# A change to a kernel

A Trainium2 kernel in raw Bass. Each change is traced through the code before it is run; then its result is given, and at the end why.

## The inputs

From the reference program:

~~~python
D_MODEL = 1024
BATCH = 1
SEQ = 512
DEPTH = 1
CHUNK = 64
D_MIX = D_MODEL
ATTN_HEADS = 8
ATTN_KV_HEADS = 2
HEAD_DIM = 64
ATTN_GROUP = ATTN_HEADS // ATTN_KV_HEADS
WINDOW = 128
WIN_CHUNKS = WINDOW // CHUNK
BAND = (WIN_CHUNKS + 1) * CHUNK
D_ATTN = ATTN_HEADS * HEAD_DIM
D_KV = ATTN_KV_HEADS * HEAD_DIM
POOL_WINDOWS = (2, 4, 8, 16)
POOL_GROUPS = len(POOL_WINDOWS)
D_POOL = D_MIX - D_ATTN
POOL_GROUP_DIM = D_POOL // POOL_GROUPS
D_IN = D_ATTN + 2 * D_KV + D_POOL
REL_BUCKETS = 32
REL_MAX_DIST = 128
PEER_KEYS = 128
PEER_EXPERTS = PEER_KEYS * PEER_KEYS
PEER_HEADS = 8
PEER_TOPK = 16
PEER_QDIM = 256
PEER_HALF = PEER_QDIM // 2
PEER_TOKEN_BLOCK = 128
EPS = 1e-6
NEG_INF = -1e30
DEPTH_2 = 2
GRID_W = 64
CTX_LEN = 256
N_MIXERS = 4
NORM_EPS = 1e-6
ROPE_THETA = 10000.0
BLOCK = 128
NEG_INF_2 = -1e30
DIFF_HEADS = D_MODEL // (2 * HEAD_DIM)
DIFF_V_DIM = 2 * HEAD_DIM
DIFF_QK_WIDTH = 2 * DIFF_HEADS * HEAD_DIM
DIFF_V_WIDTH = DIFF_HEADS * DIFF_V_DIM
def setup_inputs(seed=0):
    out = dict(first_inputs(seed))
    for name, value in second_inputs(seed + 1).items():
        if name != "x":
            out[name + "_2"] = value
    return out
def setup_inputs(seed=0):
    import zlib
    import numpy as np
    out = dict(_drawn_inputs(seed))
    spreads = {}
    factors = {'norm1_g': 4.196,
     'q_norm_g': 8.0,
     'k_norm_g': 8.0,
     'attn_sinks': 8.0,
     'pool_scale': 4.859,
     'norm2_g': 49.881,
     'norm2_2': 10.149,
     'diff_q_norm_2': 8.0,
     'diff_k_norm_2': 8.0,
     'diff_lam_q1_2': 64.0,
     'diff_lam_k1_2': 64.0,
     'diff_lam_q2_2': 200.0,
     'diff_lam_k2_2': 8.0,
     'diff_subln_2': 40.296,
     'rel_bias': 3.129,
     'sc_w_in_2': 3.597,
     'sc_conv_w_2': 3.606,
     'sc_w_out_2': 3.606}
    for name, (base, spread) in spreads.items():
        noise = np.random.default_rng([zlib.crc32(name.encode()), seed]).standard_normal(out[name].shape)
        drawn = base * np.exp(spread * noise) if base else spread * noise
        out[name] = jnp.asarray(drawn.astype(out[name].dtype))
    for name, factor in factors.items():
        out[name] = (out[name] * factor).astype(out[name].dtype)
    return out
~~~

## The kernel

This version passes the check below. Parts that the changes do not touch are left out, as marked.

~~~python
from contextlib import ExitStack
import numpy as np
import concourse.bass as bass
from concourse import mybir
F32 = mybir.dt.float32
F32R = mybir.dt.float32r
I32 = mybir.dt.int32
U32 = mybir.dt.uint32
ACT = mybir.ActivationFunctionType
ALU = mybir.AluOpType
AX_X = mybir.AxisListType.X
P = 128
D = 1024
DC = D // P
T = 512
TT = T // P
TC = 256
# ... lines 18 to 27 left out
PEER_HEADS = 8
TOPK = 16
SLOTS = PEER_HEADS * TOPK
# ... lines 31 to 36 left out
U_WQ = U_WOUT + DC
U_PEER = U_WQ + 2 * PEER_HEADS
GROUP = P // 2
GROUPS = P // GROUP
U_VALUES = U_PEER + P
U_DIFF = U_PEER + 2 * P
# ... lines 43 to 49 left out
RING = 8
# ... lines 51 to 81 stand in the diff
    for name, width in widths:
# ... lines 83 to 85 left out
PAR, N_PAR = columns([("norm1", 8), ("norm2", 8), ("qg", 1), ("kg", 1), ("pool_scale", 4), ("sinks", 8),
                      ("n1", 16), ("n2", 16), ("dq", 1), ("dk", 1), ("subln", 1), ("ada_b", 96),
# ... lines 88 to 98 stand in the diff
        size = (nc.sbuf_bytes_remaining - 128) // 64 * 64
        base = (nc.sbuf_base + 63) // 64 * 64
        ctx.enter_context(nc.sbuf_tensor("arena", [P, size // 4], F32, align_bytes=64))
        def at(name, off, shape, dt=F32):
            assert off + int(np.prod(shape[1:])) * 4 <= size, (name, off, size)
            return nc.alloc_sbuf_tensor_at(name, shape, dt, offset=base + int(off))
        sems = {}
        def sem(name):
            if name not in sems:
                sems[name] = ctx.enter_context(nc.semaphore(name))
            return sems[name]
# ... lines 110 to 112 left out
        stage = at("stage", 64 * KB, [P, 2, BUNCH, T])
        X = 80 * KB
        x = at("x", X, [P, DC, T])
        R0 = X + 16 * KB
        hn_hi = at("hn_hi", R0, [P, DC, T], F32R)
        hn_lo = at("hn_lo", R0 + 16 * KB, [P, DC, T], F32R)
        R1 = R0 + 32 * KB
        mix_hi = at("mix_hi", R1, [P, DC, T], F32R)
        mix_lo = at("mix_lo", R1 + 16 * KB, [P, DC, T], F32R)
        R2 = R1 + 32 * KB
        END = (size - 4 * (N_PAR + N_CON + 192 + 128)) // 64 * 64 - 64
# ... lines 124 to 127 left out
        NT = END // 64 * 64 - 12 * KB
# ... lines 129 to 167 left out
        expert = at("expert", R2 + 23 * KB + 512, [P, SLOTS])
        same = at("same", R2 + 12 * KB, [P, TOPK, SLOTS])
        turned = at("turned", R2 + 24 * KB, [P, DC, 32])
        pick_c = at("pick_c", R2 + 26 * KB, [P, 2, 32])
# ... lines 172 to 188 stand in the diff
        gel = at("gel", R2 + 16 * KB, [P, 2, T])
# ... lines 190 to 197 stand in the diff
        cn_hi = at("cn_hi", 72 * KB, [P, DC, TC], F32R)
        cn_lo = at("cn_lo", 64 * KB, [P, DC, TC], F32R)
# ... lines 200 to 216 left out
        ps = ctx.enter_context(nc.psum_tensor("ps", [P, 8, 512], F32))
# ... lines 218 to 220 left out
        def cc(name, a=0, n=None):
            o, w = CON[name]
            return con[:, o + a:o + a + (w - a if n is None else n)]
        ident, blocks, ones, rot, iota = (cc(n) for n in ("ident", "blocks", "ones", "rot", "iota"))
# ... lines 225 to 230 left out
        NORMS = [(x, T, pc("norm1"), None, hn_hi, hn_lo),
# ... lines 232 to 238 left out
        WHOLE = {0: 0, 3: 1, 2: 2, 5: 3}
        SEAM = {1: 0, 4: 1, 6: 2}
        HALVES = (slice(0, T // 2), slice(T // 2, T))
# ... lines 242 to 254 left out
        value_lo_ready = sem("value_lo_ready")
        mine_at = sem("mine_at")
# ... lines 257 to 267 stand in the diff
        sq_added = sem("sq_added")
        mean_ready = sem("mean_ready")
# ... lines 270 to 278 left out
        half_nrm, half_hi, half_ready = sem("half_nrm"), sem("half_hi"), sem("half_ready")
# ... lines 280 to 292 left out
        tk_done = sem("tk_done")
        sc_ready = sem("sc_ready")
        subk_in = sem("subk_in")
        gel_done = sem("gel_done")
        p_ready = sem("p_ready")
        y_full = sem("y_full")
        ada_used = sem("ada_used")
        ada_summed = sem("ada_summed")
# ... lines 301 to 322 left out
        std_ready = sem("std_ready")
# ... lines 324 to 339 left out
        x_spilled = sem("x_spilled")
        x_back = sem("x_back")
        cs_in = sem("cs_in")
        ctx_in_sem = sem("ctx_in_sem")
# ... lines 344 to 350 stand in the diff
        lam_s = sem("lam_s")
# ... lines 352 to 357 left out
        a_stored = [sem("a_stored0"), sem("a_stored1")]
        a_loaded = [sem("a_loaded0"), sem("a_loaded1")]
        p_hi_ready = sem("p_hi_ready")
        ada_landed = [sem(f"ada_landed{k}") for k in range(ADA_SLOTS)]
# ... lines 362 to 369 left out
        def _(sp):
            def load_unit(u, per=0, i=None, of=None):
# ... lines 372 to 379 left out
                sp.dma_start(raw[:, s], src).then_inc(landed[s], 16)
# ... lines 381 to 388 left out
                    load_unit(u)
# ... lines 390 to 397 stand in the diff
            sp.dma_start(poolw[:, :, :], pool_w).then_inc(con2_in, 16)
            load_range(RING, U_WIN + 15)
            sp.wait_ge(rel_stored, 16)
# ... lines 401 to 403 left out
            sp.wait_ge(zero_made, 1)
# ... lines 405 to 409 left out
            def load_ada(m):
                if m >= ADA_SLOTS:
                    sp.wait_ge(ada_used, m - ADA_SLOTS + 1)
# ... lines 413 to 425 stand in the diff
            sp.wait_ge(a_stored[0], 16 * (P // BUNCH // 2))
            sp.dma_start(cT[:, :, :], ctx_in).then_inc(ctx_in_sem, 16)
# ... lines 428 to 431 left out
            for c in range(DC):
                sp.wait_ge(x_done, X_ALL - DC + c + 1)
                sp.dma_start(out[:, c], x[:, c]).then_inc(out_stored, 16)
            sp.wait_ge(out_stored, 16 * DC)
        @block.gpsimd
        def _(pool):
            def low_part(u, per=0, i=None):
                pool.wait_ge(hi_ready, u + 1 if i is None else i * per + (u + 1))
                for part in range(4):
                    cols = slice(part * (D // 4), (part + 1) * (D // 4))
                    last = nc.gpsimd.tensor_tensor(lo[:, u % RING, cols], raw[:, u % RING, cols],
                                                   hi[:, u % RING, cols].bitcast(F32), ALU.subtract)
                last.then_inc(lo_ready, 1)
# ... lines 445 to 455 left out
            def pick(k):
                pool.indirect_dma_start(picked[:, k:k + 1], None, act_dram.rearrange("u j (t o) -> (u j t) o", o=1),
                                        bass.IndirectOffsetOnAxis(act_at[:, k:k + 1], 0))\
                    .then_inc(picks_in[k // PICKS], 16)
# ... lines 460 to 468 stand in the diff
                                        gsum[:, t - 1, k:k + 1], None).then_inc(scattered[t - 1], 16)
# ... lines 470 to 472 left out
            for n, (t, h) in enumerate(SCATTERS):
                pool.wait_ge(heads_joined, PEER_HEADS * (t - 1) + h + 1)
                if h:
                    pool.wait_ge(scattered[t - 1], 16 * TOPK * h)
                for k in range(TOPK):
                    burst, of = (TOPK * n + k) // BURST, TOPK * len(SCATTERS) // BURST
                    if k % BURST == 0:
# ... lines 480 to 498 stand in the diff
            mm = nc.tensor.matmul
            def unit_chunk(u, c):
                s, cols = u % RING, slice(c * P, (c + 1) * P)
                return hi[:, s, cols], lo[:, s, cols]
            def mm3(dst, wh, wl, ah, al, start, stop):
                mm(dst, wh, ah, start=start, stop=False)
                mm(dst, wh, al, start=False, stop=False)
# ... lines 506 to 515 stand in the diff
                for c in range(DC):
                    if ready is not None:
                        pe.wait_ge(ready[0], ready[1] + c + 1)
                    wh, wl = unit_chunk(u, c)
                    last = mm3(dst, wh, wl, ah[:, c], al[:, c], c == 0, c == DC - 1)
                last.then_inc(unit_used, 1)
            def norm(k):
                W = NORMS[k][1]
                pe.wait_ge(sq_added, (DC - 1) * (WHOLE[k] + 1))
                mm(ps[:, SQUARES_BANK[k], :W], ones, std[:, :W], start=True, stop=True).then_inc(mean_ready, 1)
# ... lines 526 to 657 left out
            def ada_sum(s, i=None):
                pe.wait_ge(ada_used, DC * (s + 1) if i is None else i * (2 * DC) + DC * (s + 1))
                if s >= 2:
# ... lines 661 to 695 stand in the diff
                unit_in(u, RING, i)
                pe.wait_ge(p_ready, v + 1 if i is None else i * RING + (v + 1))
                for n, m in enumerate(FINAL if final else range(DC)):
                    if first and m == DC // 2:
                        pe.wait_ge(gel_done, P)
                    wh, wl = unit_chunk(u, m)
                    last = mm3(ps[:, (4 + m) % DC, G:T], wh, wl, gp_hi[:, v % 4, 0:DENSE], gp_lo[:, v % 4, 0:DENSE], first,
# ... lines 703 to 711 stand in the diff
            pe.wait_ge(ada_turned, SECTIONS)
# ... lines 713 to 720 left out
            pe.sem_inc(unit_used, 1)
# ... lines 722 to 910 left out
        def _(act):
# ... lines 912 to 972 left out
            def seam(k, u0):
# ... lines 974 to 993 left out
# ... lines 994 to 1000 stand in the diff
# ... lines 1001 to 1075 left out
            act.dma_start(subk[:, :, :], subkeys).then_inc(subk_in, 16)
# ... lines 1077 to 1079 left out
            activation(csilu[:, :, :].rearrange("p v c -> p (v c)"), par[:, o:o + 2 * w], ACT.Silu)\
# ... lines 1081 to 1086 stand in the diff
                split_hi(U_WQ + n + AHEAD)
            def gelu(u):
                used(U_PEER + u)
# ... lines 1090 to 1101 stand in the diff
                    .then_inc(g_loaded[s % 2], 16)
            def load_acts(g, i=None):
                units = slice(BUNCH * g, BUNCH * (g + 1)) if i is None else bass.ds(i * (4 * BUNCH) + BUNCH * g, BUNCH)
                act.dma_start(abuf[:, g % 2], act_dram[units, :, G:T].rearrange("u j t -> j u t"))\
                    .then_inc(a_loaded[g % 2], 16)
            for u in range(P):
                gelu(u)
                if u in EXP_AT:
                    n = EXP_AT.index(u)
                    act.wait_ge(gx_ready, n + 1)
# ... lines 1112 to 1131 stand in the diff
                        act.dma_start(gbuf[:, 0, units], gate_dram[units].rearrange("i j t -> j i t"))\
                            .then_inc(loaded, 16)
                    load_gates(1)
# ... lines 1135 to 1141 stand in the diff
                    load_acts(acts, i)
                if gates is not None:
                    load_gates(gates, i)
                split_hi(U_VALUES + v + AHEAD, 2 * RING, i)
# ... lines 1146 to 1168 stand in the diff
            def head_evict(m, n):
# ... lines 1170 to 1312 left out
        def _(dve):
            V = nc.vector
            chain = [0]
            def link(ins):
                chain[0] += 1
                ins.then_inc(dve_done, 1)
                dve.wait_ge(dve_done, chain[0])
            def square_sum(k, c):
                W = NORMS[k][1]
# ... lines 1322 to 1507 left out
            for n in range(2 * PEER_HEADS):
# ... lines 1509 to 1522 left out
                last.then_inc(tk_done, 1)
            dve.wait_ge(tk_done, 2 * PEER_HEADS)
# ... lines 1525 to 1527 left out
            def unit_low(u):
                dve.wait_ge(hi_ready, u + 1)
                V.tensor_tensor(lo[:, u % RING], raw[:, u % RING], hi[:, u % RING].bitcast(F32),
                                ALU.subtract).then_inc(value_lo_ready, 1)
            def ada_part(m):
                s, k = m // DC, m % DC
# ... lines 1534 to 1549 stand in the diff
                if s:
                    dve.wait_ge(mod_ready, s)
                link(V.transpose(turned[:, :, :].rearrange("p b r -> p (b r)"), ps[:, 6 + s % 2, 0:2 * P]))
                V.sem_inc(ada_turned, 1)
                V.tensor_tensor(modraw[:, s].rearrange("p (v n) -> p v n", v=2),
                                turned[:, :, 0:2].rearrange("p n v -> p v n"),
                                pc("ada_b", DC * s, DC).unsqueeze(1).broadcast_to([P, 2, DC]), ALU.add)\
                    .then_inc(mod_ready, 1)
# ... lines 1558 to 1562 left out
            def select(t):
# ... lines 1564 to 1602 left out
                to = gate if t else mine[:, :].rearrange("p (h k) -> p h k", k=TOPK)
                link(V.tensor_tensor(to, gate, gsm[:, 1, :].unsqueeze(2).broadcast_to([P, PEER_HEADS, TOPK]), ALU.mult))
            def join_gates(t):
                V.tensor_copy(gsum[:, t - 1, 0:TOPK], sel[:, t, 2, 0:TOPK])
                link(V.tensor_scalar(sel[:, t, 0, :], expert[:, :], float(DENSE), cc("token"), ALU.mult, ALU.add))
                link(V.tensor_scalar(gidx[:, t - 1, :], sel[:, t, 0, :], float((t - 1) * P), None, ALU.add))
                V.sem_inc(heads_joined, 1)
                for h in range(1, PEER_HEADS):
                    slots, upto = slice(TOPK * h, TOPK * (h + 1)), TOPK * (h + 1)
                    pairs = [P, TOPK, upto]
# ... lines 1613 to 1617 left out
                    V.sem_inc(heads_joined, 1)
                    lows(JOIN_LOWS[t][h - 1])
            def gains():
                dve.wait_ge(mod_ready, SECTIONS)
                for k, (name, layer, section, v) in enumerate([("n1", 0, 1, 0), ("n1", 0, 1, 1), ("n2", 0, 4, 0),
                                                               ("n1", 1, 1, 0), ("n2", 1, 4, 0)]):
# ... lines 1624 to 1646 stand in the diff
                for m in range(2 * (u - ADA_LOW), 2 * (u - ADA_LOW) + 2):
                    if m < SECTIONS * DC:
                        ada_part(m)
# ... lines 1650 to 1658 stand in the diff
                if v == 0:
# ... lines 1660 to 1664 left out
                if v >= 4:
                    dve.wait_ge(unit_used, U_VALUES + v - 3)
# ... lines 1667 to 1672 left out
                                ALU.subtract).then_inc(p_ready, 1)
# ... lines 1674 to 1693 stand in the diff
                V.scalar_tensor_tensor(cnrm[:, c], cT[:, c], gain(1)[:, c:c + 1], crstd[:, :], ALU.mult, ALU.mult)\
                    .then_inc(nrm_ready, 1)
            def context_low(c):
                dve.wait_ge(hn_hi_ready, DC * WHOLE[3] + c + 1)
# ... lines 1698 to 1700 left out
            for v in range(P):
# ... lines 1702 to 1717 stand in the diff
                if n > 1:
# ... lines 1719 to 1725 stand in the diff
            V.tensor_scalar(gain(8)[:, 0:1], pc("dq"), HD ** -0.5, None, ALU.mult)
# ... lines 1727 to 1830 left out
            def feed_forward(L, U, x0):
# ... lines 1832 to 1843 left out
                def add_down(g, u, i=None, sums=False):
                    for m in range(DC):
# ... lines 1846 to 1850 left out
                        V.scalar_tensor_tensor(x[:, m], ps[:, 4 + m % 4, :], mod(L, 5)[:, m:m + 1], x[:, m],
                                               ALU.mult, ALU.add).then_inc(x_done, 1)
# ... lines 1853 to 1861 left out
                for g in range(8, 10):
# ... lines 1863 to 1869 stand in the diff
            for b in range(2):
# ... lines 1871 to 1895 left out
def constants():
    con = np.zeros((P, N_CON), np.float32)
    def put(name, value):
        o, w = CON[name]
        con[:, o:o + w] = value
# ... lines 1901 to 1912 left out
    pair = np.zeros((P, 4))
    for v in range(2):
# ... lines 1915 to 1921 stand in the diff
    put("epsd", EPS * DOWN)
    put("inv", np.concatenate([1.0 / np.minimum(np.arange(TOPK) + 1, w) for w in POOL_WINDOWS])[None, :])
# ... lines 1924 to 1929 left out
    first = 64 * (q // 64)
    con2[:, o:o + w] = np.where((k >= first) & (k < first + 192), 0.0, LOW)
    rows, cols = np.arange(T) // 64, np.arange(T) % 64
# ... lines 1933 to 1935 left out
    trig = np.stack([np.cos(ang), np.sin(ang)], axis=1).astype(np.float32)
    return con, con2, trig
def build(nc, arrays):
    aps = [nc.dram_tensor(n, a.shape, mybir.dt.from_np(a.dtype), kind="ExternalInput").ap() for n, a in arrays.items()]
    out = nc.dram_tensor("out_dram", (P, DC, T), F32, kind="ExternalOutput").ap()
    rel = nc.dram_tensor("rel_dram", (HEADS, P * REL), F32, kind="Internal").ap()
    gates = nc.dram_tensor("gate_dram", (P, P, DENSE), F32, kind="Internal").ap()
    acts = nc.dram_tensor("act_dram", (P, P, T), F32, kind="Internal").ap()
    xs = nc.dram_tensor("x_dram", (P, DC, T), F32, kind="Internal").ap()
    build_program(nc, *aps, out, rel, gates, acts, xs)
def kernel(**inputs):
    import concourse.bacc as _bacc
# ... lines 1948 to 1951 left out
    def cols(v):
# ... lines 1953 to 1970 left out
        pairs = np.stack([gate, up], axis=1).reshape(-1, P, D)
# ... lines 1972 to 1977 left out
    parts.append(np.stack([sc[1], sc[2], sc[0]], axis=1).reshape(-1, P, D))
    parts.append(tiles(g["sc_w_out_2"][0]))
    parts += ff(1)
    w_units = np.concatenate(parts)
    par = np.zeros((P, N_PAR), np.float32)
    def put(name, value):
        o, w = PAR[name]
        par[:, o:o + w] = value
# ... lines 1986 to 2001 left out
    con, con2, trig = constants()
    arrays = {
# ... lines 2004 to 2009 left out
        "trig": trig,
# ... lines 2011 to 2016 stand in the diff
# ... lines 2017 to 2020 left out
~~~

## The check

Each version is built for the chip and then run in the instruction-level simulator with its race detector on. The run must end, and the outputs must be finite and agree with the reference within bounds. A version can fail by a data race, a semaphore race, a deadlock, NaN or inf, wrong values, a read of memory that it has not written, or a refusal by the build. The simulator fills memory that was never written with NaN and refuses most reads of bytes that still belong to an earlier tile.

## Change 1, to the kernel above

~~~diff
--- before.py
+++ after.py
@@ -51,31 +51,36 @@
 AHEAD = 5
 G = 128
 DENSE = T - G
+KA = 64
+HALF = G // 2
 SECTIONS = 12
 ADA_SLOTS = 6
-ADA_LOW = 59
-ADA_LOAD = 54
-LOW_FROM = 20
+ADA_LOW = 75
+ADA_LOAD = 70
+LOW_FROM = 16
 ORDER = (1, 2, 3, 0)
-EXP_AT = (5, 20, 35, 52)
+EXP_AT = (5, 25, 46, 67)
 SCATTERS = [(1, 0), (1, 1), (1, 2), (2, 0), (1, 3), (2, 1), (1, 4), (2, 2), (1, 5), (3, 0), (2, 3), (3, 1), (1, 6),
             (2, 4), (3, 2), (1, 7), (2, 5), (3, 3), (2, 6), (3, 4), (2, 7), (3, 5), (3, 6), (3, 7)]
-SELECT_LOWS = {1: (0, 0, 0, 0), 2: (1, 2, 2, 1), 3: (4, 2, 2, 0), 0: (4, 2, 1, 0)}
-JOIN_LOWS = {1: (0, 0, 0, 0, 0, 0, 0), 2: (1, 1, 1, 2, 1, 2, 1), 3: (2, 1, 1, 1, 2, 2, 0)}
+SELECT_LOWS = {1: (0, 0, 0, 0), 2: (5, 2, 2, 1), 3: (5, 2, 2, 1), 0: (5, 2, 2, 1)}
+JOIN_LOWS = {1: (0, 0, 0, 1, 2, 2, 1), 2: (2, 1, 1, 2, 2, 2, 1), 3: (2, 1, 1, 2, 2, 2, 1)}
 ZEROS = 8
-ACTS_AT = P - 3
-LOADS_AT = P - 2
+ACTS_AT = P - 5
+LOADS_AT = P - 3
+OWN_AT = P - 5
 BURST = 4
-STEPS = 96
+STEPS = 100
 BUNCH = 4
 SPAN = 8
 ROWS = 4
 PICKS = 16
 LAG = AHEAD - 1
-FIRST_ROW = 8
-LAST_ROW = 125
-CTX_LOAD = 109
-CTX_SQUARE = 112
+PAIRS = 4
+PAIR_STEPS = [3 + 84 * k // HALF for k in range(HALF)]
+ROW_STEPS = [89 + 37 * k // HALF for k in range(HALF)]
+POOL_LOWS = (2, 5, 7)
+CTX_SQUARE = 4
+CTX_MEAN = 20
 FINAL = (6, 7, 0, 1, 2, 3, 4, 5)
 def columns(widths):
     at, out = 0, {}
@@ -88,11 +93,13 @@
                       ("c", 8), ("cc", 8), ("conv", 24), ("lam", 256), ("rel_bias", 8)])
 CON, N_CON = columns([("ident", 128), ("blocks", 128), ("ones", 128), ("rot", 128), ("iota", 128),
                       ("one", 1), ("eps", 1), ("epsd", 1), ("inv", 64), ("pair", 4),
-                      ("fold", G), ("token", 1)])
+                      ("fold", HALF), ("token", 1)])
 CON2, N_CON2 = columns([("onehot", REL), ("band", BAND)])
+def by_pool(v):
+    return RING <= v < P and v % RING in POOL_LOWS
 def behind(s):
     return (s - 1 if 1 <= s <= 2 * DC else None), (s - 2 if 2 <= s < 2 * DC + 2 else None)
-def build_program(nc, w_units, x_in, ctx_in, params, consts, consts2, trig, pool_w, subkeys, ada_w, out,
+def build_program(nc, w_units, x_in, ctx_in, params, consts, consts2, trig, pool_w, subkeys, ada_w, uv_rows, out,
                   rel_dram, gate_dram, act_dram, x_dram):
     KB = 1024
     with ExitStack() as ctx:
@@ -172,17 +179,24 @@
         csilu = at("csilu", R2 + 27 * KB, [P, 2, DC])
         araw = [at(f"araw{k}", off, [P, D]) for k, off in enumerate(
             (NT, NT + 4 * KB, NT + 8 * KB, R2, R1 + 16 * KB, R1 + 20 * KB))]
-        acc = at("ada_sums", R1, [P, 2, 2, D])
+        acc = at("ada_sums", R2 + 12 * KB, [P, 2, D])
+        acc_ctx = at("ada_context_sums", R1, [P, 2, D])
         assert R2 + 28 * KB <= NT
         mine = at("mine", R1 + 28 * KB, [P, G])
-        row_at = at("row_at", R1 + 28 * KB + 2560, [P, G], I32)
-        act_at = at("act_at", R1 + 28 * KB + 3072, [P, G], I32)
-        picked = at("picked", R1 + 28 * KB + 3584, [P, G])
+        row_at = at("row_at", R1 + 28 * KB + 2560, [P, HALF], I32)
+        act_at = at("act_at", R1 + 28 * KB + 3072, [P, HALF], I32)
+        picked = at("picked", R1 + 28 * KB + 3584, [P, HALF])
         gbuf = at("gbuf", R1, [P, 2, SPAN, DENSE])
         abuf = at("abuf", NT, [P, 2, BUNCH, DENSE])
         assert 8 * SPAN * DENSE <= 24 * KB and 8 * BUNCH * DENSE <= 12 * KB
+        pair_at = at("pair_at", R1 + 28 * KB + 512, [P, HALF], I32)
+        share = at("own_gates", R1 + 28 * KB + 768, [P, 2, HALF])
+        dots = at("own_dots", R1 + 28 * KB + 1280, [P, HALF])
+        weight = at("own_weights", R1 + 28 * KB + 1536, [P, HALF])
+        hown = at("own_h", R1 + 24 * KB, [P, D])
+        pairs = [at(f"uv_pair{k}", off, [P, 2, D]) for k, off in enumerate((X, X + 8 * KB, R0, R0 + 8 * KB))]
         vrows = at("value_rows", R0, [P, ROWS, D])
-        own = at("own_values", R0 + 4 * ROWS * KB, [P, D])
+        own = at("own_values", R0 + 16 * KB, [P, 2, D])
         gp_hi = at("gp_hi", R2, [P, 4, T], F32R)
         gp_lo = at("gp_lo", R2 + 8 * KB, [P, 4, T], F32R)
         gp = at("gp", R2 + 16 * KB, [P, 4, T])
@@ -190,8 +204,8 @@
         pf = at("pf", R2 + 20 * KB, [P, 2, T])
         pp_hi = at("pp_hi", R1, [P, 2, 4, T], F32R)
         pp_lo = at("pp_lo", R1 + 16 * KB, [P, 2, 4, T], F32R)
-        cfirst = at("context_first", R1, [P, DC, TC])
-        csq = at("context_squares", R1 + 8 * KB, [P, DC, TC])
+        cfirst = at("context_first", NT, [P, DC, TC])
+        csq = at("context_squares", NT + 8 * KB, [P, 4, TC])
         crstd = at("context_rstd", R2 + 28 * KB, [P, TC])
         cnrm = at("context_nrm", R0 + 24 * KB, [P, DC, TC])
         cT = at("cT", 64 * KB, [P, DC, TC])
@@ -257,11 +271,14 @@
         zero_made, zeroed = sem("zero_made"), sem("zeroed")
         heads_joined = sem("heads_joined")
         scattered = [sem(f"scattered{t}") for t in range(TT - 1)]
-        picks_in = [sem(f"picks_in{k}") for k in range(G // PICKS)]
+        picks_in = [sem(f"picks_in{k}") for k in range(HALF // PICKS)]
         rows_in = [sem(f"rows_in{k}") for k in range(ROWS)]
         row_added = sem("row_added")
+        pairs_in = [sem(f"pairs_in{k}") for k in range(PAIRS)]
+        dots_made, dots_gelu, pair_added = sem("dots_made"), sem("dots_gelu"), sem("pair_added")
+        own_turned = sem("own_turned")
         consts_in = sem("consts_in")
-        x_loaded, con2_in = [sem(f"x_loaded{c}") for c in range(DC)], sem("con2_in")
+        x_loaded, con2_in = [sem(f"x_loaded{c}") for c in range(DC // 2)], sem("con2_in")
         x_done = sem("x_done")
         out_stored = sem("out_stored")
         sq_ready = sem("sq_ready")
@@ -344,7 +361,6 @@
         sc_c = sem("sc_c")
         sc_cu = sem("sc_cu")
         mod_ready = sem("mod_ready")
-        gains_ready = sem("gains_ready")
         dve_done = sem("dve_done")
         cact_ready, cact_made = sem("cact_ready"), sem("cact_made")
         lam_e = sem("lam_e")
@@ -390,8 +406,8 @@
             sp.dma_start(par[:, :], params).then_inc(consts_in, 16)
             load_unit(0)
             sp.dma_start(con[:, :], consts).then_inc(consts_in, 16)
-            for c in range(DC):
-                sp.dma_start(x[:, c], x_in[:, c]).then_inc(x_loaded[c], 16)
+            for c in range(0, DC, 2):
+                sp.dma_start(x[:, c:c + 2], x_in[:, c:c + 2]).then_inc(x_loaded[c // 2], 16)
             for u in range(1, RING):
                 load_unit(u)
             sp.dma_start(con2[:, :], consts2).then_inc(con2_in, 16)
@@ -413,13 +429,12 @@
                 sp.dma_start(araw[m % ADA_SLOTS][:, :], ada_w[m]).then_inc(ada_landed[m % ADA_SLOTS], 16)
             sp.wait_ge(half_ready, 2 * DC)
             sp.wait_ge(sc_ready, 2 * PEER_HEADS)
+            sp.dma_start(cfirst[:, :, :], ctx_in).then_inc(ctx_in_sem, 16)
             for u in range(P):
                 load_unit(U_PEER + RING + u)
-                if u == CTX_LOAD:
-                    sp.wait_ge(mod_ready, SECTIONS)
-                    sp.dma_start(cfirst[:, :, :], ctx_in).then_inc(ctx_in_sem, 16)
                 if u == ADA_LOAD:
                     sp.wait_ge(mine_at, 2)
+                    sp.wait_ge(mean_ready, WHOLE[3] + 1)
                 for m in range(2 * (u - ADA_LOAD), 2 * (u - ADA_LOAD) + 2):
                     if 0 <= m < SECTIONS * DC:
                         load_ada(m)
@@ -460,9 +475,17 @@
             def fetch(k):
                 if k >= ROWS:
                     pool.wait_ge(row_added, k - ROWS + 1)
+                else:
+                    pool.wait_ge(pair_added, HALF)
                 pool.indirect_dma_start(vrows[:, k % ROWS, :], None, w_units.rearrange("u p n -> (u p) n"),
                                         bass.IndirectOffsetOnAxis(row_at[:, k:k + 1], 0))\
                     .then_inc(rows_in[k % ROWS], 16)
+            def fetch_pair(k):
+                if k >= PAIRS:
+                    pool.wait_ge(pair_added, k - PAIRS + 1)
+                pool.indirect_dma_start(pairs[k % PAIRS].rearrange("p a d -> p (a d)"), None, uv_rows,
+                                        bass.IndirectOffsetOnAxis(pair_at[:, k:k + 1], 0))\
+                    .then_inc(pairs_in[k % PAIRS], 16)
             def scatter(t, k):
                 pool.indirect_dma_start(gate_dram.rearrange("i j (t o) -> (i j t) o", o=1),
                                         bass.IndirectOffsetOnAxis(gidx[:, t - 1, k:k + 1], 0),
@@ -480,19 +503,26 @@
                         pool.wait_ge(hi_ready, U_PEER + LOW_FROM + STEPS * burst // of + 2)
                     scatter(t, TOPK * h + k)
             pool.wait_ge(mine_at, 2)
+            pool.wait_ge(x_spilled, 16)
+            for k in range(2):
+                fetch_pair(k)
             pool.wait_ge(unit_used, U_VALUES)
-            for s in a_stored:
-                pool.wait_ge(s, 16 * (P // BUNCH // 2))
-            for k in range(PICKS):
-                pick(k)
-            for k in range(ROWS):
-                fetch(k)
-            for k in range(ROWS, G):
-                ahead = PICKS + 2 * (k - ROWS) if k < ROWS + PICKS else 2 * PICKS - ROWS + k
-                for n in range(ahead, ahead + (2 if k < ROWS + PICKS else 1)):
-                    if n < G:
-                        pick(n)
-                fetch(k)
+            for k in range(2, PAIRS):
+                fetch_pair(k)
+            for v in range(P):
+                if by_pool(v + LAG):
+                    low_part(U_VALUES + v + LAG)
+                for k in range(PAIRS, HALF):
+                    if PAIR_STEPS[k - PAIRS] + 1 == v:
+                        fetch_pair(k)
+                if v == PICKS:
+                    for sent in a_stored:
+                        pool.wait_ge(sent, 16 * (P // BUNCH // 2))
+                if PICKS <= v < PICKS + HALF:
+                    pick(v - PICKS)
+                for k in range(HALF):
+                    if v == (ROW_STEPS[0] - 2 if k < ROWS else ROW_STEPS[k - ROWS]):
+                        fetch(k)
             low_range(U_DIFF + LAG, N_UNITS)
         @block.tensor
         def _(pe):
@@ -506,10 +536,16 @@
                 return mm(dst, wl, ah, start=False, stop=stop)
             def unit_in(u, per=0, i=None):
                 made, n = lo_ready, u + 1
+                v = u - U_VALUES
+                turns = sum(by_pool(w) for w in range(min(v, P - 1) + 1))
                 if U_PEER + LOW_FROM <= u < U_DIFF + LAG:
-                    made, n = value_lo_ready, u + 1 - (U_PEER + LOW_FROM)
+                    if by_pool(v):
+                        n, per = U_PEER + LOW_FROM + turns, len(POOL_LOWS)
+                    else:
+                        made, n = value_lo_ready, u + 1 - (U_PEER + LOW_FROM) - turns
+                        per -= len(POOL_LOWS) if v >= 0 else 0
                 elif u >= U_DIFF + LAG:
-                    n -= U_DIFF + LAG - (U_PEER + LOW_FROM)
+                    n -= U_DIFF + LAG - (U_PEER + LOW_FROM) - turns
                 pe.wait_ge(made, n if i is None else i * per + n)
             def project(u, dst, ah, al, per=0, i=None, ready=None):
                 unit_in(u, per, i)
@@ -661,35 +697,43 @@
                     pe.wait_ge(ada_turned, s - 1 if i is None else i * 2 + (s - 1))
                 sides = range(2 if s < 2 else 1)
                 for v in sides:
-                    rows = acc[:, s % 2, v].rearrange("p (b q r) -> p q b r", q=4, r=32)
+                    rows = (acc_ctx if v else acc)[:, s % 2].rearrange("p (b q r) -> p q b r", q=4, r=32)
                     for q in range(4):
                         last = mm(ps[32 * q:32 * q + 32, 6 + s % 2, 0:2 * P].rearrange("p (b r) -> p b r", r=32),
                                   pick_c[:, v, :], rows[:, q], start=v == 0, stop=v == sides[-1])
                 last.then_inc(ada_summed, 1)
+            def own_rows():
+                for c in range(DC):
+                    for part in (hn_hi, hn_lo):
+                        for b in range(2):
+                            last = mm(ps[HALF * b:HALF * (b + 1), 4 + c // 4, (c % 4) * P:(c % 4 + 1) * P],
+                                      part[:, c, 0:KA].bitcast(F32), ident, start=part is hn_hi, stop=part is hn_lo)
+                last.then_inc(own_turned, 1)
             def key_unit(u, i=None):
                 if u >= 4:
                     pe.wait_ge(gel_done, u - 3 if i is None else i * RING + (u - 3))
-                project(U_PEER + u, ps[:, u % 4, :], hn_hi, hn_lo, RING, i)
-                if i is None and u == CTX_SQUARE + DC + 2:
+                project(U_PEER + u, ps[:, u % 4, KA:T], hn_hi[:, :, KA:T], hn_lo[:, :, KA:T], RING, i)
+                if i is None and u == CTX_MEAN:
                     pe.wait_ge(sq_added, (DC - 1) * (WHOLE[3] + 1))
+                    pe.wait_ge(tk_done, 2 * PEER_HEADS)
                     mm(ps[:, 4, 0:TC], ones, csq[:, 0, :], start=True, stop=True).then_inc(mean_ready, 1)
+                if i is None and u == OWN_AT:
+                    own_rows()
                 s, after = (u - ADA_LOW - 3) // 4, (u - ADA_LOW - 3) % 4
                 if after == 0 and 0 <= s < SECTIONS:
                     ada_sum(s, i)
             pe.wait_ge(cact_ready, 1)
-            for u in range(LOW_FROM):
+            for u in range(3 * RING):
+                key_unit(u)
+            with pe.Fori(0, 4) as i:
+                for k in range(RING):
+                    key_unit(3 * RING + k, i)
+            for u in range(7 * RING, 11 * RING):
                 key_unit(u)
             with pe.Fori(0, 3) as i:
                 for k in range(RING):
-                    key_unit(LOW_FROM + k, i)
-            for u in range(LOW_FROM + 3 * RING, LOW_FROM + 5 * RING):
-                if u == ADA_LOW + 3:
-                    pe.wait_ge(tk_done, 2 * PEER_HEADS)
-                key_unit(u)
-            with pe.Fori(0, 4) as i:
-                for k in range(RING):
-                    key_unit(LOW_FROM + 5 * RING + k, i)
-            for u in range(LOW_FROM + 9 * RING, P):
+                    key_unit(11 * RING + k, i)
+            for u in range(14 * RING, P):
                 key_unit(u)
             def value_unit(v, i=None, first=False, final=False):
                 u = U_VALUES + v
@@ -703,9 +747,11 @@
                                final)
                     if final:
                         if n == 0:
-                            pe.wait_ge(row_added, G)
-                        last = mm(ps[:, (4 + m) % DC, 0:G], own[:, m * P:(m + 1) * P], cc("fold"), start=True,
-                                  stop=True)
+                            pe.wait_ge(pair_added, HALF)
+                            pe.wait_ge(row_added, HALF)
+                        for b in range(2):
+                            last = mm(ps[:, (4 + m) % DC, b * HALF:(b + 1) * HALF], own[:, b, m * P:(m + 1) * P],
+                                      cc("fold"), start=True, stop=True)
                         last.then_inc(y_full, 1)
                     elif m == DC - 1:
                         last.then_inc(unit_used, 1)
@@ -994,7 +1040,7 @@
                 for c in range(DC):
                     seam_high(k, 1, c)
             def row_high(c):
-                act.wait_ge(x_loaded[c], 16)
+                act.wait_ge(x_loaded[c // 2], 16)
                 activation(hn_hi[:, c], x[:, c], ACT.Identity, scale=pc("norm1", c, 1)).then_inc(hn_hi_ready, 1)
             def head_root(m):
                 act.wait_ge(win_bs, m + 1)
@@ -1081,6 +1127,9 @@
                 .then_inc(cact_made, 1)
             for n in range(2 * PEER_HEADS):
                 used(U_WQ + n)
+                if n == 2:
+                    act.wait_ge(half_ready, 2 * DC)
+                    act.dma_start(x_dram, x[:, :, :]).then_inc(x_spilled, 16)
                 if n >= 2:
                     act.wait_ge(sc_ready, n - 1)
                 activation(qh[:, n % 2], ps[:, n % 4, :], ACT.Copy).then_inc(q_ev, 1)
@@ -1090,12 +1139,12 @@
                 g = u // BUNCH
                 if u % BUNCH == 0 and g >= 2:
                     act.wait_ge(a_stored[g % 2], 16 * (g // 2))
-                activation(stage[:, g % 2, u % BUNCH], ps[:, u % 4, :], ACT.Gelu).then_inc(gel_done, 1)
+                activation(stage[:, g % 2, u % BUNCH, KA:T], ps[:, u % 4, KA:T], ACT.Gelu).then_inc(gel_done, 1)
                 split_hi(U_PEER + u + AHEAD)
                 if u % BUNCH == BUNCH - 1:
                     act.wait_ge(gel_done, u + 1)
-                    act.dma_start(act_dram[BUNCH * g:BUNCH * (g + 1)].rearrange("u j t -> j u t"),
-                                  stage[:, g % 2]).then_inc(a_stored[g % 2], 16)
+                    act.dma_start(act_dram[BUNCH * g:BUNCH * (g + 1), :, KA:T].rearrange("u j t -> j u t"),
+                                  stage[:, g % 2, :, KA:T]).then_inc(a_stored[g % 2], 16)
             def load_gates(s, i=None):
                 units = slice(SPAN * s, SPAN * (s + 1)) if i is None else bass.ds(i * (2 * SPAN) + SPAN * s, SPAN)
                 act.dma_start(gbuf[:, s % 2], gate_dram[units].rearrange("i j t -> j i t"))\
@@ -1112,20 +1161,26 @@
                     activation(sel[:, ORDER[n], 2, :], sel[:, ORDER[n], 2, :], ACT.Exp).then_inc(gx_done, 1)
                 if 0 <= u - CTX_SQUARE < DC:
                     act.wait_ge(ctx_in_sem, 16)
-                    activation(csq[:, u - CTX_SQUARE, :], cfirst[:, u - CTX_SQUARE], ACT.Square).then_inc(sq_ready, 1)
-                if u == CTX_SQUARE + DC + 3:
+                    c = u - CTX_SQUARE
+                    if c >= 4:
+                        act.wait_ge(sq_added, (DC - 1) * WHOLE[3] + c - 3)
+                    activation(csq[:, 1 + (c - 1) % 3 if c else 0, :], cfirst[:, c], ACT.Square).then_inc(sq_ready, 1)
+                if u == CTX_MEAN + 1:
                     act.wait_ge(mean_ready, WHOLE[3] + 1)
                     activation(crstd[:, :], ps[:, 4, 0:TC], ACT.Sqrt, bias=eps, scale=P / D).then_inc(std_ready, 1)
                 if u == ACTS_AT:
-                    act.wait_ge(mine_at, 2)
                     act.wait_ge(ada_used, SECTIONS * DC)
-                    act.wait_ge(ada_summed, SECTIONS)
-                    act.wait_ge(mean_ready, WHOLE[3] + 1)
                     for s in a_stored:
                         act.wait_ge(s, 16)
                     for g in range(2):
                         load_acts(g)
+                if u == OWN_AT + 1:
+                    act.wait_ge(mine_at, 2)
+                    act.wait_ge(own_turned, 1)
+                    activation(hown[:, :], ps[:, 4:6, :].rearrange("p b n -> p (b n)"), ACT.Copy).then_inc(own_turned, 1)
                 if u == LOADS_AT:
+                    act.wait_ge(ada_used, SECTIONS * DC)
+                    act.wait_ge(ada_summed, 2)
                     for s in scattered:
                         act.wait_ge(s, 16 * SLOTS)
                     for units, loaded in ((slice(0, BUNCH), g_first), (slice(BUNCH, SPAN), g_loaded[0])):
@@ -1135,7 +1190,7 @@
             def value_hi(v, i=None, gates=None, acts=None):
                 act.wait_ge(w_chain, v + 1 if i is None else i * (2 * RING) + (v + 1))
                 activation(gp_hi[:, v % 4, 0:DENSE], gp[:, v % 4, 0:DENSE], ACT.Copy).then_inc(p_hi_ready, 1)
-                if acts == 2 and i is None:
+                if acts == 2:
                     for s in a_stored:
                         act.wait_ge(s, 16 * (P // BUNCH // 2))
                 if acts is not None:
@@ -1146,23 +1201,28 @@
             def context_high(c):
                 act.wait_ge(nrm_ready, DC * (WHOLE[3] - 1) + c + 1)
                 activation(cn_hi[:, c], cnrm[:, c], ACT.Identity, bias=gain(6)[:, c:c + 1]).then_inc(hn_hi_ready, 1)
-            for v in range(RING):
-                value_hi(v, acts=2 if v == BUNCH else None)
-                if v >= BUNCH:
+            def own_gelu(k):
+                act.wait_ge(dots_made, k + 1)
+                activation(weight[:, k:k + 1], dots[:, k:k + 1], ACT.Gelu).then_inc(dots_gelu, 1)
+            for v in range(P):
+                value_hi(v, gates=v // SPAN + 1 if v % SPAN == 0 and SPAN <= v < P - SPAN else None,
+                         acts=v // BUNCH + 1 if v % BUNCH == 0 and BUNCH <= v < P - BUNCH else None)
+                if BUNCH <= v < 2 * BUNCH:
                     for c in range(2 * (v - BUNCH), 2 * (v - BUNCH) + 2):
                         context_high(c)
-            with act.Fori(0, P // (2 * RING) - 1) as i:
-                for v in range(2 * RING):
-                    value_hi(RING + v, i, gates={0: 2, SPAN: 3}.get(v), acts=3 + v // BUNCH if v % BUNCH == 0 else None)
-            for v in range(P - RING, P):
-                value_hi(v, acts=P // BUNCH - 1 if v == P - RING else None)
+                for k in range(HALF):
+                    if PAIR_STEPS[k] == v:
+                        own_gelu(k)
+                if v == PAIR_STEPS[-1] + 4:
+                    act.wait_ge(pair_added, HALF)
+                    act.dma_start(x[:, :, :], x_dram).then_inc(x_back, 16)
             for c in range(DC):
                 square(2, c)
             act.wait_ge(x_done, X_WO)
             act.dma_start(x_dram, x[:, :, :]).then_inc(x_spilled, 16)
             norm(2)
             act.wait_ge(hn_ready, DC * (WHOLE[2] + 1))
-            act.wait_ge(x_spilled, 16)
+            act.wait_ge(x_spilled, 32)
             act.dma_start(cs[:, :, :], trig).then_inc(cs_in, 16)
             def context_bank(n):
                 return ps[:, 2 + n // 2 % 2, TC * (n % 2):TC * (n % 2 + 1)]
@@ -1534,16 +1594,17 @@
                 dve.wait_ge(ada_landed[m % ADA_SLOTS], 16 * (m // ADA_SLOTS + 1))
                 if m == 0:
                     dve.wait_ge(cact_made, 1)
-                if k:
+                if m:
                     dve.wait_ge(ada_used, m)
-                elif s >= 2:
+                if k == DC - 1 and s >= 2:
                     dve.wait_ge(ada_summed, s - 1)
                 for v in range(2 if s < 2 else 1):
-                    part, c = acc[:, s % 2, v], csilu[:, v, k:k + 1]
+                    part = acc_ctx[:, s % 2] if v else ps[:, 4:6, :].rearrange("p b n -> p (b n)")
+                    to, c = acc[:, s % 2] if k == DC - 1 and v == 0 else part, csilu[:, v, k:k + 1]
                     if k == 0:
-                        last = V.tensor_scalar(part, araw[m % ADA_SLOTS][:, :], c, None, ALU.mult)
+                        last = V.tensor_scalar(to, araw[m % ADA_SLOTS][:, :], c, None, ALU.mult)
                     else:
-                        last = V.scalar_tensor_tensor(part, araw[m % ADA_SLOTS][:, :], c, part, ALU.mult, ALU.add)
+                        last = V.scalar_tensor_tensor(to, araw[m % ADA_SLOTS][:, :], c, part, ALU.mult, ALU.add)
                 last.then_inc(ada_used, 1)
             def turn(s):
                 dve.wait_ge(ada_summed, s + 1)
@@ -1624,23 +1685,31 @@
                     V.scalar_tensor_tensor(gain(k), modraw[:, 6 * layer + section, DC * v:DC * (v + 1)], 1.0,
                                            pc(name, DC * layer, DC), ALU.add, ALU.mult)
                 link(V.tensor_copy(gain(6), modraw[:, 0, DC:2 * DC]))
-                V.sem_inc(gains_ready, 1)
-            def context_beside(u):
-                c = u - CTX_SQUARE - LAG - 1
-                if 1 <= c < DC:
+            def context_sums():
+                for c in range(1, DC):
                     dve.wait_ge(sq_ready, DC * WHOLE[3] + c + 1)
                     if c > 1:
                         dve.wait_ge(sq_added, (DC - 1) * WHOLE[3] + c - 1)
-                    V.tensor_tensor(csq[:, 0, :], csq[:, 0, :], csq[:, c, :], ALU.add).then_inc(sq_added, 1)
-                if c == DC + 4:
-                    dve.wait_ge(std_ready, WHOLE[3] + 1)
-                    link(V.reciprocal(crstd[:, :], crstd[:, :]))
+                    V.tensor_tensor(csq[:, 0, :], csq[:, 0, :], csq[:, 1 + (c - 1) % 3, :], ALU.add)\
+                        .then_inc(sq_added, 1)
+            def context_root():
+                dve.wait_ge(std_ready, WHOLE[3] + 1)
+                link(V.reciprocal(crstd[:, :], crstd[:, :]))
             for t in ORDER[:-1]:
                 select(t)
                 join_gates(t)
+                if t == ORDER[0]:
+                    context_sums()
             select(ORDER[-1])
-            V.tensor_scalar(row_at[:, :], expert[:, :], float(U_VALUES * P), None, ALU.add).then_inc(mine_at, 1)
-            V.tensor_scalar(act_at[:, :], expert[:, :], float(T), cc("token"), ALU.mult, ALU.add).then_inc(mine_at, 1)
+            context_root()
+            first, second = slice(0, HALF), slice(HALF, G)
+            for to, of in ((first, first), (second, second)):
+                V.tensor_copy(pair_at[to, :], expert[first, of])
+                V.tensor_scalar(row_at[to, :], expert[second, of], float(U_VALUES * P), None, ALU.add)
+                V.tensor_scalar(act_at[to, :], expert[second, of], float(T), cc("token")[second, :], ALU.mult, ALU.add)
+                V.tensor_copy(share[to, 0, :], mine[first, of])
+                link(V.tensor_copy(share[to, 1, :], mine[second, of]))
+            V.sem_inc(mine_at, 2)
             lows(ADA_LOW - key_lows[0])
             for u in range(ADA_LOW, P + LAG):
                 lows(1)
@@ -1650,9 +1719,7 @@
                 s, after = (u - ADA_LOW - 8) // 4, (u - ADA_LOW - 8) % 4
                 if after == 0 and 0 <= s < SECTIONS:
                     turn(s)
-                if u == CTX_LOAD + 3:
-                    gains()
-                context_beside(u)
+            gains()
             def weigh(v):
                 g, k = v // BUNCH, v % BUNCH
                 s, n = v // SPAN, v % SPAN
@@ -1674,20 +1741,35 @@
             def weigh_picks(b):
                 cols = slice(PICKS * b, PICKS * (b + 1))
                 dve.wait_ge(picks_in[b], 16 * PICKS)
-                link(V.tensor_tensor(picked[:, cols], picked[:, cols], mine[:, cols], ALU.mult))
+                link(V.tensor_tensor(picked[:, cols], picked[:, cols], share[:, 1, cols], ALU.mult))
             def add_row(k):
                 if k % PICKS == 0:
                     weigh_picks(k // PICKS)
                 dve.wait_ge(rows_in[k % ROWS], 16 * (k // ROWS + 1))
                 if k == 0:
-                    last = V.tensor_scalar(own[:, :], vrows[:, 0, :], picked[:, 0:1], None, ALU.mult)
+                    last = V.tensor_scalar(own[:, 1], vrows[:, 0, :], picked[:, 0:1], None, ALU.mult)
                 else:
                     dve.wait_ge(row_added, k)
-                    last = V.scalar_tensor_tensor(own[:, :], vrows[:, k % ROWS, :], picked[:, k:k + 1], own[:, :],
+                    last = V.scalar_tensor_tensor(own[:, 1], vrows[:, k % ROWS, :], picked[:, k:k + 1], own[:, 1],
                                                   ALU.mult, ALU.add)
                 last.then_inc(row_added, 1)
-            ROW_STEPS = [FIRST_ROW + (k if k < PICKS else PICKS + (k - PICKS) * (LAST_ROW - FIRST_ROW - PICKS) // (G - PICKS))
-                         for k in range(G)]
+            def dot_pair(k):
+                dve.wait_ge(pairs_in[k % PAIRS], 16 * (k // PAIRS + 1))
+                u_row = pairs[k % PAIRS][:, 0]
+                if k == 0:
+                    dve.wait_ge(own_turned, 2)
+                V.scalar_tensor_tensor(u_row, u_row, 1.0, hown[:, :], ALU.mult, ALU.mult, accum_out=dots[:, k:k + 1])\
+                    .then_inc(dots_made, 1)
+            def add_pair(k):
+                dve.wait_ge(dots_gelu, k + 1)
+                w, v_row = weight[:, k:k + 1], pairs[k % PAIRS][:, 1]
+                link(V.tensor_tensor(w, w, share[:, 0, k:k + 1], ALU.mult))
+                if k == 0:
+                    last = V.tensor_scalar(own[:, 0], v_row, w, None, ALU.mult)
+                else:
+                    dve.wait_ge(pair_added, k)
+                    last = V.scalar_tensor_tensor(own[:, 0], v_row, w, own[:, 0], ALU.mult, ALU.add)
+                last.then_inc(pair_added, 1)
             def context_scale(c):
                 dve.wait_ge(ctx_in_sem, 32)
                 dve.wait_ge(unit_used, U_VALUES)
@@ -1702,16 +1784,24 @@
                 if v + 1 < P:
                     weigh(v + 1)
                 value_lo(v)
-                unit_low(U_VALUES + v + LAG)
+                if not by_pool(v + LAG):
+                    unit_low(U_VALUES + v + LAG)
                 if 2 <= v < 6:
                     for c in range(2 * (v - 2), 2 * (v - 2) + 2):
                         context_scale(c)
                 if 6 <= v < 10:
                     for c in range(2 * (v - 6), 2 * (v - 6) + 2):
                         context_low(c)
-                for k in range(G):
+                for k in range(HALF):
+                    if PAIR_STEPS[k] + 1 == v:
+                        add_pair(k)
+                for k in range(HALF):
+                    if PAIR_STEPS[k] == v:
+                        dot_pair(k)
+                for k in range(HALF):
                     if ROW_STEPS[k] == v:
                         add_row(k)
+            dve.wait_ge(x_back, 16)
             for n, m in enumerate(FINAL):
                 dve.wait_ge(y_full, n + 1)
                 V.tensor_tensor(x[:, m], ps[:, (4 + m) % DC, :], x[:, m], ALU.add).then_inc(x_done, 1)
@@ -1719,7 +1809,7 @@
                     square_sum(2, n - 1)
             square_sum(2, DC - 1)
             norm(2)
-            dve.wait_ge(x_spilled, 16)
+            dve.wait_ge(x_spilled, 32)
             for v in range(2):
                 link(V.tensor_tensor(lamt[:, 0:HD], pc("lam", 2 * v * HD, HD), pc("lam", (2 * v + 1) * HD, HD), ALU.mult))
                 link(V.reduce_sum(lamt[:, HD + v:HD + v + 1], lamt[:, 0:HD], AX_X))
@@ -1863,7 +1953,7 @@
                     weighed(g + 1, U + 4 + 6 * g)
                     add_down(g, U + 8 + 6 * g)
                 add_down(10, U + 64, sums=L == 0)
-            dve.wait_ge(x_back, 32)
+            dve.wait_ge(x_back, 48)
             seam(4, U_WO, mod(0, 2))
             feed_forward(0, U_FF0, X_FF0)
             norm(5)
@@ -1915,7 +2005,7 @@
         for a in range(2):
             pair[32 * v + a, 2 * v + a] = pair[64 + 32 * v + a, 2 * v + a] = 1.0
     put("pair", pair)
-    put("fold", r[:, None] % G == np.arange(G)[None, :])
+    put("fold", r[:, None] % HALF == np.arange(HALF)[None, :])
     put("token", (r % G)[:, None])
     put("one", 1.0)
     put("eps", EPS)
@@ -2011,6 +2101,7 @@
         "pool_mats": g["pool_w"][0].transpose(1, 0, 2),
         "sub_keys": g["peer_subkeys"][0].reshape(2 * PEER_HEADS, P, P).transpose(2, 0, 1),
         "ada_units": g["ada_w_2"].reshape(2, DC, P, 6, D).transpose(0, 3, 1, 2, 4).reshape(SECTIONS * DC, P, D),
+        "uv_rows": np.concatenate([g["peer_u"][0], g["peer_v"][0]], axis=1),
     }
     arrays = {k: np.ascontiguousarray(v) for k, v in arrays.items()}
     nc = _bacc.Bacc("TRN2", target_bir_lowering=False, num_devices=1)
~~~

### Trace

1. Hunks in order.
- Constants: KA=64, HALF=64, ADA_LOW 75, ADA_LOAD 70, LOW_FROM 16, EXP_AT, SELECT_LOWS, JOIN_LOWS, OWN_AT 123, CTX_SQUARE 4, CTX_MEAN 20, PAIR_STEPS, ROW_STEPS, POOL_LOWS.
- `fold` narrows to HALF; `by_pool` and the `uv_rows` argument are added.
- Buffers: `acc` to R2+12K, `acc_ctx` at R1, `pair_at`, `share`, `dots`, `weight`, `hown`, `pairs`, `own` doubled; `cfirst` and `csq` (4 slots) to NT.
- Semaphores: `pairs_in`, `dots_made`, `dots_gelu`, `pair_added`, `own_turned`; `x_loaded` by pairs; `gains_ready` dropped.
- SP: paired x loads, the context load moved ahead of the unit loop, and a `mean_ready` wait at ADA_LOAD.
- Pool: `fetch_pair`, some low parts, picks and rows by step.
- PE: `unit_in` counts, `own_rows` in banks 4 and 5, columns KA:T, a new split of the key loop, two fold matmuls.
- ACT: x spilled early, context squares at u=4..11, `hown` copy, `own_gelu`, x reload.
- DVE: ada sums in PSUM banks 4 and 5, `context_sums`, `context_root`, pair work.
- Waits on `x_spilled` become 32 and on `x_back` 48; host arrays follow.

2. Space. `gbuf` is 2*8*384*4 = 24576 bytes, R1 to R1+24K; `hown` takes R1+24K to R1+28K. Above R1+28K: `mine` 0–512, `pair_at` 512–768, `share` 768–1280, `dots` 1280–1536, `weight` 1536–1792, `row_at` from 2560. The printed names are disjoint; what lines 129 to 167 put between 512 and 2560 is left out. `pairs` cover X to X+16K (x) and R0 to R0+16K (hn_hi). Pool fetches the first two after `x_spilled` 16 and the other two after `unit_used` U_VALUES. That closes x and hn_hi for PE's key reads.

3. `unit_in`. For v=10, `by_pool(10)` holds (10%8=2), turns=1, so PE waits `lo_ready` U_PEER+16+1; Pool's first extra `low_part` comes at v=6 for unit 10. For v=8, turns=0 and the wait is on `value_lo_ready`. Per 8 units Pool makes 3 and DVE 5, matching `per -= len(POOL_LOWS)`. Units v=8..127 give 45 turns, and the units from U_DIFF+LAG add 45 back. The value loop's own bounds are left out. The printed counts agree.

4. `own_rows`. Does it meet DVE's ada sums in banks 4 and 5? It runs at u=123. `ada_sum(11)` runs at u=75+3+44=122 and waits `ada_used` 96, the last ada write. Operands: lhsT [128,64], rhs ident [128,128], out 64 partitions at 0 or 64. `start` for chunk c clears bits over the bank and its written quadrants, as the Trainium skill's PSUM page says, but the earlier chunks are complete and their data stays. Closed by the `ada_used` wait.

5. DVE ada sum for v=0: `araw` in SBUF, `part` in PSUM, and `to` is `part`, except at k=DC-1, where it is `acc` in SBUF. Only one tensor input is in PSUM, which the skill's PSUM page allows on VectorE. `csilu` is a pointer scalar. Each m waits `ada_used` m, which orders the read-modify-writes.

6. PE loops. 0–23 unrolled, 24–55 Fori, 56–87 unrolled, 88–111 Fori, 112–127 unrolled. Sums fall at 78, 82, 86, then 90 and 94 in the second Fori with 2 per trip, then 114, 118, 122. Coverage is complete.

7. Key lows against EXP_AT. DVE starts at unit 16. JOIN_LOWS[1] sums to 6, SELECT_LOWS[2][0] is 5, so 27 units are ready, and ACT at u=25 needs 26. Then 16+6+10+11+5=48 against 47 at u=46, and 16+6+10+11+10+11+5=69 against 68 at u=67. The total before ADA_LOW is 74, so `lows(75-74)` is 1. The exact place of each wait in `select` is left out, but the margins hold if it follows the first lows.

8. Context squares. ACT, in order, at step u does `gelu(u)`, then for c=u-4:
`if c >= 4: act.wait_ge(sq_added, (DC - 1) * WHOLE[3] + c - 3)`.
WHOLE[3]=1 and DC=8. Trips: u=4, c=0, slot 0; u=5, 6, 7 take slots 1, 2, 3, no wait; u=8, c=4, slot 1 again, wait `sq_added` >= 7+1 = 8. The last is u=11, c=7, waiting for 11. Only the whole norm 0 adds before this, 7 in all, as PE's `(DC - 1) * (WHOLE[3] + 1)` = 14 confirms. Which instruction makes increment 8? `context_sums` with c=1, on DVE.

9. Where is that on DVE? `select(t)`, `join_gates(t)`, then `if t == ORDER[0]: context_sums()`. ORDER[0]=1, so `join_gates(1)` comes wholly before it. Inside its h loop stands `lows(JOIN_LOWS[t][h - 1])`. For t=1 the row is (0,0,0,1,2,2,1): at h=4 `lows(1)` makes the first DVE low, unit U_PEER+16, since `unit_in` counts `value_lo_ready` from U_PEER+LOW_FROM. `unit_low` begins `dve.wait_ge(hi_ready, u + 1)`, so it needs `hi_ready` U_PEER+17.

10. Who raises `hi_ready` that far? ACT's `gelu(u)` calls `split_hi(U_PEER + u + AHEAD)` with AHEAD=5. The loop before ends at U_WQ+15+5 = U_PEER+4, so `gelu(0)` continues at U_PEER+5. `gelu(8)` splits U_PEER+13, giving `hi_ready` U_PEER+14. Unit 16 is split in `gelu(11)`, three steps after ACT's wait at u=8. ACT at u=8 needs DVE's `context_sums`; DVE needs ACT's `gelu(11)`.

11. Can another path break it? The exponent at u=5 lets DVE finish `select(1)`, but not pass h=4 of `join_gates(1)`. Pool's `low_part` waits on `hi_ready` itself and does not raise `sq_added`. PE's sum at u=20 lies beyond, and with ACT halted `gel_done` stops at 9, so PE stops soon after. The body of `lows` is left out, but its calls `lows(1)` and `lows(ADA_LOW - key_lows[0])` and the counts in `unit_in` fix its argument as a number of units. In the kernel before the change, JOIN_LOWS[1] was all zeros and the squares came at u=112 with eight slots, so this cycle did not exist.

12. Remaining places. `row_at` and `act_at` use `expert[second]`, `act_at` with the token scalar from the same partitions, and `fold` modulo 64 sums both halves into the right 64 columns. `own_turned` goes 1 by PE, 2 by ACT, before DVE's wait for 2. `x_back` is waited for at 16 before the final add. No finding.

13. Weighing. The cycle of steps 8 to 10 rests on fixed in-order streams and does not depend on timing: ACT at u=8 waits for `sq_added` 8, and DVE at h=4 waits for `hi_ready` U_PEER+17. It is met early in the key units, before the pair path runs. The uncertain points, the hidden buffers above R1+28K and the value loop's bounds, come later. The forecast is a deadlock.

Verdict before the run: it deadlocks (chance of passing: 3 in 100).

### Result

The version deadlocked.

~~~text
DeadlockException: Deadlock detected!
simulate(): machine quiescent with 20 timeline(s) still parked — deadlock:
  core 0 I-1068: parked on SemWait { wait: SyncWait { sync_type: semaphore, id: 108, ant_name: Some("hi_ready"), wait_mode: sem_ge_imm, wait_value: Some(49), wait_reg: None }, receive_overhead_ns: 35 }
  core 0 I-14783: parked on SemWait { wait: SyncWait { sync_type: semaphore, id: 145, ant_name: Some("sq_added"), wait_mode: sem_ge_imm, wait_value: Some(8), wait_reg: None }, receive_overhead_ns: 8 }
[cut]
~~~

## Trying a fix

Steps 8 to 10 found it: the parked wait for `sq_added` 8 is ACT's at u=8. The wait for `hi_ready` 49 is likely Pool's `low_part`, two below DVE's 51, which the cut part hides. `context_sums()` must precede the lows in `join_gates(1)`.

~~~diff
--- before.py
+++ after.py
@@ -1698,7 +1698,7 @@
             for t in ORDER[:-1]:
                 select(t)
-                join_gates(t)
                 if t == ORDER[0]:
                     context_sums()
+                join_gates(t)
             select(ORDER[-1])
             context_root()
~~~

`select(1)` has no lows and needs only the exponent of u=5. `context_sums` then follows ACT's squares to u=11, where PE still lives on the low parts below unit 16, which Pool makes. DVE's lows start afterwards and reach unit 21 before `select(2)`, past PE's mean at u=20. No count changes. The risk lies in what the deadlock hid: left-out tiles near `crstd`, `hown` and NT, and the value loop's bounds. Chance of passing: 75 in 100.

The patched version passed the check.

The run confirms that the new order breaks the cycle and that the rest passes the simulator's check; the patched version was not run on a chip. The patch cures the fault: ring, waits and JOIN_LOWS stay. It gives up the overlap of `join_gates(1)` with the squares up to u=11. That DVE's wait is 51, and what `select(1)` waits for, rest on left-out lines. The "must" in the try holds for the small ring with its slot waits, for the squares where they stand, at u=4 to 11, and for `context_sums()` kept as one call; starting the squares later, or moving the first lows of `join_gates(1)` behind `context_sums()`, would be another way and was not tried.

## Why change 1 failed

The rule, from the code: each stream is in order, so a wait may not precede, in its own stream, the increment that would free it, even by way of another engine. Before the change all of JOIN_LOWS[1] was zero, `csq` had eight slots with no slot wait on ACT, and the squares came at u=112. A chip would hang too (not run); the Trainium skill's page on debugging hangs lists unsatisfiable semaphore waits as a usual cause.

The trace in hindsight. The forecast was right. Steps 8 to 10 decided it, and they hold: the slot wait on ACT is printed exactly, and the split that DVE needs lies three steps past the halt. Recounted, the last slot wait is 7+7-3=11, `gel_done` stops at 9, and the lows run 27, 48, 69 and 74, as stated. Steps 3 and 9 lean on left-out bodies (the value loops, `lows`). The patched version passed with only the order of two calls changed, which bears out the cycle of step 9; it also ran to the end with the buffers and counts of steps 2, 3 and 7 as they were, so no fault showed there, though no hunk of them was tested alone. No second fault was named, and none showed.

To carry over. When a buffer is cut to a small ring and the producer gains a wait for the consumer, check what the consumer must do before its first consumption, and whether any of that needs a later increment from the same producer.
